# PSUM bank rotation for the second merge, and reordered turns, residual loads, input splits and row sums in the recurrent stage

A Trainium2 kernel in raw Bass, reviewed for correctness before it was run.

## The reference

~~~python
import jax, jax.numpy as jnp
from jax import lax
import numpy as np
D_MODEL = 1024
BATCH = 1
SEQ = 2048
DEPTH = 2
CHUNK = 64
N_MIXERS = 2
N_ATTN_LAYERS = (DEPTH + 1) // 2
N_RNN_LAYERS = DEPTH // 2
ATTN_HEADS = 16
ATTN_HEAD_DIM = D_MODEL // ATTN_HEADS
ATTN_WIDTH = ATTN_HEADS * ATTN_HEAD_DIM
Q_BLOCK = 128
RNN_WIDTH = D_MODEL
RNN_BLOCK_WIDTH = 256
RNN_BLOCKS = RNN_WIDTH // RNN_BLOCK_WIDTH
CONV_WIDTH = 4
LRU_C = 8.0
DEEPNORM_ALPHA = (2.0 * DEPTH) ** 0.25
DEEPNORM_BETA = (8.0 * DEPTH) ** -0.25
LN_EPS = 1e-5
kernel_name = "fox_rglru_deepnorm_hybrid"
def layer_norm(x, g, b):
    xf = x.astype(jnp.float32)
    mu = jnp.mean(xf, axis=-1, keepdims=True)
    var = jnp.mean(jnp.square(xf - mu), axis=-1, keepdims=True)
    y = (xf - mu) * lax.rsqrt(var + LN_EPS) * g.astype(jnp.float32) + b.astype(jnp.float32)
    return y.astype(x.dtype)
def forgetting_attention(x, w_in, b_f, w_out):
    B, S, _ = x.shape
    H, Dh = ATTN_HEADS, ATTN_HEAD_DIM
    proj = jnp.einsum("bsd,de->bse", x, w_in)
    q, k, v, gate = jnp.split(proj[..., :4 * ATTN_WIDTH], 4, axis=-1)
    f_logit = proj[..., 4 * ATTN_WIDTH:].astype(jnp.float32) + b_f.astype(jnp.float32)
    cum = jnp.cumsum(jax.nn.log_sigmoid(f_logit), axis=1).transpose(0, 2, 1)
    def heads(t):
        return t.reshape(B, S, H, Dh).transpose(0, 2, 1, 3)
    q = heads(q) * (Dh ** -0.5)
    k = heads(k)
    v = heads(v)
    outs = []
    for blk in range(S // Q_BLOCK):
        q0 = blk * Q_BLOCK
        q1 = q0 + Q_BLOCK
        s = jnp.einsum("bhqd,bhkd->bhqk", q[:, :, q0:q1], k[:, :, :q1]).astype(jnp.float32)
        s = s + cum[:, :, q0:q1, None] - cum[:, :, None, :q1]
        causal = (q0 + jnp.arange(Q_BLOCK))[:, None] >= jnp.arange(q1)[None, :]
        p = jax.nn.softmax(jnp.where(causal, s, -jnp.inf), axis=-1)
        outs.append(jnp.einsum("bhqk,bhkd->bhqd", p.astype(v.dtype), v[:, :, :q1]))
    o = jnp.concatenate(outs, axis=2).transpose(0, 2, 1, 3).reshape(B, S, ATTN_WIDTH)
    return jnp.einsum("bse,ed->bsd", o * jax.nn.silu(gate), w_out)
def rglru_block(x, w_in, conv_w, conv_b, w_a, b_a, w_i, b_i, lam, w_out):
    B, S, _ = x.shape
    proj = jnp.einsum("bsd,de->bse", x, w_in)
    u, gate = jnp.split(proj, 2, axis=-1)
    u_pad = jnp.pad(u, ((0, 0), (CONV_WIDTH - 1, 0), (0, 0)))
    u = conv_b + sum(u_pad[:, tap:tap + S] * conv_w[tap] for tap in range(CONV_WIDTH))
    ub = u.reshape(B, S, RNN_BLOCKS, RNN_BLOCK_WIDTH)
    r = jax.nn.sigmoid(jnp.einsum("bsnc,ncd->bsnd", ub, w_a).reshape(B, S, RNN_WIDTH) + b_a)
    i = jax.nn.sigmoid(jnp.einsum("bsnc,ncd->bsnd", ub, w_i).reshape(B, S, RNN_WIDTH) + b_i)
    log_a = -LRU_C * r.astype(jnp.float32) * jax.nn.softplus(-lam.astype(jnp.float32))
    a = jnp.exp(log_a)
    bterm = jnp.sqrt(-jnp.expm1(2.0 * log_a)) * (i * u).astype(jnp.float32)
    def combine(left, right):
        a1, b1 = left
        a2, b2 = right
        return a1 * a2, a2 * b1 + b2
    _, h = lax.associative_scan(combine, (a, bterm), axis=1)
    y = h.astype(x.dtype) * jax.nn.silu(gate)
    return jnp.einsum("bse,ed->bsd", y, w_out)
def setup_inputs(seed: int = 0) -> dict:
    key = jax.random.key(seed)
    ks = jax.random.split(key, 16)
    nA, nR = N_ATTN_LAYERS, N_RNN_LAYERS
    f32 = jnp.float32
    x = jax.random.normal(ks[0], (BATCH, SEQ, D_MODEL), f32)
    ln_g = 1.0 + 0.02 * jax.random.normal(ks[1], (DEPTH, D_MODEL), f32)
    ln_b = 0.02 * jax.random.normal(ks[2], (DEPTH, D_MODEL), f32)
    attn_w_in = jax.random.normal(ks[3], (nA, D_MODEL, 4 * ATTN_WIDTH + ATTN_HEADS), f32) * D_MODEL ** -0.5
    attn_b_f = jax.random.uniform(ks[4], (nA, ATTN_HEADS), f32, 1.0, 4.0)
    attn_w_out = jax.random.normal(ks[5], (nA, ATTN_WIDTH, D_MODEL), f32) * (ATTN_WIDTH ** -0.5 * DEEPNORM_BETA)
    rnn_w_in = jax.random.normal(ks[6], (nR, D_MODEL, 2 * RNN_WIDTH), f32) * D_MODEL ** -0.5
    rnn_conv_w = jax.random.normal(ks[7], (nR, CONV_WIDTH, RNN_WIDTH), f32) * CONV_WIDTH ** -0.5
    rnn_conv_b = 0.02 * jax.random.normal(ks[8], (nR, RNN_WIDTH), f32)
    rnn_w_a = jax.random.normal(ks[9], (nR, RNN_BLOCKS, RNN_BLOCK_WIDTH, RNN_BLOCK_WIDTH), f32) * RNN_BLOCK_WIDTH ** -0.5
    rnn_b_a = 0.02 * jax.random.normal(ks[10], (nR, RNN_WIDTH), f32)
    rnn_w_i = jax.random.normal(ks[11], (nR, RNN_BLOCKS, RNN_BLOCK_WIDTH, RNN_BLOCK_WIDTH), f32) * RNN_BLOCK_WIDTH ** -0.5
    rnn_b_i = 0.02 * jax.random.normal(ks[12], (nR, RNN_WIDTH), f32)
    a0 = jax.random.uniform(ks[13], (nR, RNN_WIDTH), f32, 0.9, 0.999)
    rnn_lambda = jnp.log(a0) - jnp.log1p(-a0)
    rnn_w_out = jax.random.normal(ks[14], (nR, RNN_WIDTH, D_MODEL), f32) * (RNN_WIDTH ** -0.5 * DEEPNORM_BETA)
    return {
        "x": x, "ln_g": ln_g, "ln_b": ln_b,
        "attn_w_in": attn_w_in, "attn_b_f": attn_b_f, "attn_w_out": attn_w_out,
        "rnn_w_in": rnn_w_in, "rnn_conv_w": rnn_conv_w, "rnn_conv_b": rnn_conv_b,
        "rnn_w_a": rnn_w_a, "rnn_b_a": rnn_b_a, "rnn_w_i": rnn_w_i, "rnn_b_i": rnn_b_i,
        "rnn_lambda": rnn_lambda, "rnn_w_out": rnn_w_out,
    }
def reference(x, ln_g, ln_b, attn_w_in, attn_b_f, attn_w_out, rnn_w_in, rnn_conv_w,
              rnn_conv_b, rnn_w_a, rnn_b_a, rnn_w_i, rnn_b_i, rnn_lambda, rnn_w_out):
    for layer in range(DEPTH):
        idx = layer // N_MIXERS
        if layer % N_MIXERS == 0:
            h = forgetting_attention(x, attn_w_in[idx], attn_b_f[idx], attn_w_out[idx])
        else:
            h = rglru_block(x, rnn_w_in[idx], rnn_conv_w[idx], rnn_conv_b[idx],
                            rnn_w_a[idx], rnn_b_a[idx], rnn_w_i[idx], rnn_b_i[idx],
                            rnn_lambda[idx], rnn_w_out[idx])
        x = layer_norm(DEEPNORM_ALPHA * x + h, ln_g[layer], ln_b[layer])
    return x
_drawn_inputs = setup_inputs
def setup_inputs(seed=0):
    import zlib
    import numpy as np
    out = dict(_drawn_inputs(seed))
    spreads = {}
    factors = {'rnn_conv_b': 5.87, 'rnn_b_a': 64.0, 'rnn_b_i': 55.859}
    for name, (base, spread) in spreads.items():
        noise = np.random.default_rng([zlib.crc32(name.encode()), seed]).standard_normal(out[name].shape)
        drawn = base * np.exp(spread * noise) if base else spread * noise
        out[name] = __import__('jax').numpy.asarray(drawn.astype(out[name].dtype))
    for name, factor in factors.items():
        out[name] = (out[name] * factor).astype(out[name].dtype)
    return out
~~~

## The kernel before

This version passed the check below.

Parts that the change does not touch are left out, as marked.

~~~python
import itertools
from contextlib import ExitStack
import concourse.bass as bass
from concourse import mybir
P = 128
BANK = 512
ALU = mybir.AluOpType
ACT = mybir.ActivationFunctionType
F32 = mybir.dt.float32
F32R = mybir.dt.float32r
BF16 = mybir.dt.bfloat16
AX_X = mybir.AxisListType.X
HEADS = 16
HEAD_DIM = 64
CONV_WIDTH = 4
LRU_C = 8.0
LN_EPS = 1e-5
ALPHA = (2.0 * 2) ** 0.25
STRIP = 256
MASKED = 1e30
class Alloc:
    def __init__(self, nc, ctx, stage):
        self.nc, self.ctx, self.stage = nc, ctx, stage
    def sb(self, name, shape, dt=F32):
        return self.ctx.enter_context(self.nc.sbuf_tensor(f"{self.stage}_{name}", shape, dt))
    def ps(self, name, shape, dt=F32):
        return self.ctx.enter_context(self.nc.psum_tensor(f"{self.stage}_{name}", shape, dt))
    def sem(self, name):
        return self.nc.alloc_semaphore(f"{self.stage}_{name}")
def raw(ap):
    return ap.bitcast(F32)
HELD = {}
def project(nc, stage, x, w, groups, gate_bias=None, cum=None):
# ... lines 34 to 37 left out
    ident = HELD["ident"] = HELD["memory"].enter_context(nc.sbuf_tensor("ident", [P, P], F32))
    S, D = x.shape
    KC = D // P
    ST = S // P
    NS = S // BANK
    MT = STRIP // P
    TILES = MT * NS
    RING = 4
    EARLY = 2 * TILES
    WARM = 6
    w_v = w.rearrange("(c p) f -> p c f", p=P)
    strips = [(kind, col + j * STRIP, j, dst, g) for g, (kind, col, n, dst) in enumerate(groups) for j in range(n)]
    LAST = len(strips)
    FS = [kind for kind, *_ in strips].index("rows")
    WIDE = STRIP + HEADS
    SOFT = (FS + 1) * TILES + RING
# ... lines 54 to 67 left out
    with ExitStack() as ctx:
# ... lines 69 to 117 left out
        def sync(sp, behind):
# ... lines 119 to 132 left out
            def store(t):
# ... lines 134 to 140 left out
                if kind == "split":
                    sp.dma_start(dst[:, j * STRIP + m * P:j * STRIP + (m + 1) * P, c * BANK:(c + 1) * BANK]
                                 .rearrange("t p s -> p t s"), raw(stg[s][:, :, :])).then_inc(stored[s], 16)
                elif kind == "rows":
                    hs = STRIP // HEAD_DIM
                    out = dst[q * 2 * P:(q + 1) * 2 * P, j * hs:(j + 1) * hs, :]
# ... lines 147 to 192 left out
        def tensor(pe):
            pe.wait_ge(ident_ready, 2)
            def turn(t):
                pe.wait_ge(*slot_sem(t))
                for b in range(2):
# ... lines 198 to 256 left out
            for t in range(4):
                turn(t)
            for c in range(NS):
                for b in range(4):
                    if b == 3 and c + 1 < NS:
                        turn(4 * c + 7)
                    if c + b:
                        product(4 * c + b)
                    else:
                        first_product()
                    if b < 3 and c + 1 < NS:
                        turn(4 * c + 4 + b)
            for t in range(EARLY, LAST * TILES):
                product(t)
# ... lines 271 to 417 left out
        HELD["project"] = {
# ... lines 419 to 424 left out
            "forget": lambda e: (e.wait_ge(f_stored, 64 * NS), e.wait_ge(f_prod, NS)),
            "summed": lambda e: (e.wait_ge(f_dve, 6 * NS + 1), e.wait_ge(f_scan, NS)),
        }
def wait(engine, sem, value):
# ... lines 429 to 432 left out
def attend(nc, stage, qs, ks, vs, gs, cum, ys):
    pa, ident = HELD.pop("project"), HELD["ident"]
    pa_sync, pa_gpsimd, pa_tensor, pa_scalar, pa_vector = pa["programs"]
    S = qs.shape[2]
    D = qs.shape[1]
    QT = S // P
    GT = QT // 2
    GW = 2 * P
    STEPS = 2 * QT
    GROUPS = 2 * GT
    PAIRS = D // HEAD_DIM // 2
    PB = BANK // P
    n_chunks = [(s % QT) // PB + 1 for s in range(STEPS)]
    first = [sum(n_chunks[:s]) for s in range(STEPS)]
    CH = sum(n_chunks)
    ROWS = 4
    TURN_LAG = 3
    SKIP = 3
    SB, TB = 2, 4
    HG = GT // 2
    LAG = 4
    AR = LAG + 2
    ALL = GROUPS * PAIRS
# ... lines 456 to 460 left out
    with ExitStack() as ctx:
# ... lines 462 to 503 left out
        inverse_sums = nc.dram_tensor("inverse_sums", (2, HG * GW), F32, kind="Internal").ap()
# ... lines 505 to 529 left out
        moved = a.sem("moved")
        summed = a.sem("summed")
        scaled = a.sem("scaled")
        gated = a.sem("gated")
        y_ready = a.sem("y_ready")
        def sync(sp, behind):
# ... lines 536 to 557 left out
            def load_head(it, hp):
# ... lines 559 to 565 left out
                A = HEAD_DIM
# ... lines 567 to 620 left out
        def gpsimd(pool):
            pa_gpsimd(pool)
            pa["summed"](pool)
            pa["stored"](pool, 12)
            nc.gpsimd.memset(mask[:, :], 0.0).then_inc(const_ready, 1)
# ... lines 626 to 635 left out
            def add_halves(n):
                pool.wait_ge(moved, 2 * n + 2)
                nc.gpsimd.tensor_tensor(att[:, n % AR, :], att[:, n % AR, :], low_sum[:, n % 2, :], ALU.add)\
                    .then_inc(summed, 1)
            def finish(n):
                b, f = n % 2, n // HG
# ... lines 642 to 646 left out
                wait(pool, scaled, n + 1)
                wait(pool, summed, n + 1)
                wait(pool, y_ready, n)
                nc.gpsimd.tensor_tensor(yh[:, b, :], att[:, n % AR, :], gate[:, n % 4, :], ALU.mult).then_inc(gated, 1)
# ... lines 651 to 657 left out
        def tensor(pe):
            pa_tensor(pe)
            def score(it, s, j):
                hp, i = s // QT, s % QT
                if isinstance(it, int) and it == 0 and hp == 0:
                    if i % PB == 0 and j == 0:
                        pe.wait_ge(first_rows[i // PB], 128)
                elif i == 0 and j == 0:
                    wait(pe, head_loaded[hp], 128 * (it + hp))
                c = first[s] + j
# ... lines 668 to 671 left out
                K = HEAD_DIM + 4
                nc.tensor.matmul(out, q1[hp][:, i * P:(i + 1) * P], k1[hp][:, keys], start=True, stop=False)
                nc.tensor.matmul(out, q2[hp][0:K, i * P:(i + 1) * P], k2[hp][0:K, keys], start=False, stop=True)\
                    .then_inc(scored, 1)
            def turn(it, s, j):
                if j == 0:
                    wait(pe, probs_ready, it * STEPS + s + 1)
# ... lines 679 to 686 left out
            def weigh(it, g, lo, hi):
                hp, gh, b = g // GT, g % GT, g % 2
                KT = 2 * gh + 2
                if lo == 0:
                    if isinstance(it, int) and it == 0 and hp == 0:
                        if gh % 2 == 0:
                            pe.wait_ge(first_val[gh // 2], 16)
                    elif gh == 0:
                        wait(pe, val_loaded[hp], 16 * (it + hp))
                    wait(pe, low_out, it * CH + first[2 * g + 1] + n_chunks[2 * g + 1])
# ... lines 697 to 710 left out
            def step(it, s, begun):
# ... lines 712 to 716 left out
                KT = 2 * (w_g % GT) + 2
# ... lines 718 to 723 left out
                for j in range(parts):
                    if order and order[j][0]:
                        turn(t_it, t_s, order[j][1])
                    elif order:
                        score(it, s, order[j][1])
                    if weighing:
# ... lines 730 to 741 left out
        def scalar(act, beside):
# ... lines 743 to 761 left out
            def move(it, g):
# ... lines 763 to 766 left out
                if n % HG == HG - 2:
# ... lines 768 to 770 left out
                    nc.scalar.activation(rden_rows[:, f % 2, :], ops[b][0:2 * HG, 1, 0:P], ACT.Copy).then_inc(rden_out, 1)
                wait(act, summed, n - 1)
                wait(act, gated, 2 * (n - AR + 1))
                nc.scalar.activation(att[:, n % AR, :], ops[b][0:HEAD_DIM, 0, :], ACT.Copy).then_inc(moved, 1)
                nc.scalar.activation(low_sum[:, b, :], ops[b][HEAD_DIM:P, 0, :], ACT.Copy).then_inc(moved, 1)
            def step(it, s, begun):
                def at(d, run):
                    n = s - d
                    if n >= 0 and n < STEPS:
                        run(it, n)
                    elif n < 0 and begun:
                        run(it - 1, n + STEPS)
                at(TURN_LAG, lambda t, n: [high(t, n, j) for j in range(n_chunks[n])])
# ... lines 784 to 795 left out
        def vector(dve, beside):
# ... lines 797 to 833 left out
            def finish(n):
# ... lines 835 to 840 left out
                dve.wait_ge(scaled, n + 1)
                dve.wait_ge(summed, n + 1)
                high_, low_ = result(n)
                nc.vector.tensor_tensor(high_, att[:, n % AR, :], gate[:, n % 4, :], ALU.mult).then_inc(gated, 1)
# ... lines 845 to 847 left out
            def step(it, s, begun):
                def at(d, run):
                    n = s - d
                    if n >= 0 and n < STEPS:
                        run(it, n)
                    elif n < 0 and begun:
                        run(it - 1, n + STEPS)
                t_it, t_s = (it, s - TURN_LAG) if s >= TURN_LAG else (it - 1, s - TURN_LAG + STEPS)
# ... lines 856 to 890 left out
def recur(nc, stage, us, gs, conv_w, conv_b, w_a, b_a, w_i, b_i, lam, w_out, x1, ln_g, ln_b, out):
# ... lines 892 to 895 left out
    GROUPS = at["groups"]
    S, D = x1.shape
    ys1 = nc.dram_tensor("y_gated", (2, D, S), F32, kind="Internal").ap()
    KC, ST = D // P, S // P
    NC = S // BANK
    BLOCKS = w_a.shape[0]
    CT = 2
    STEPS = BLOCKS * NC
    STRIPS = 4 * BLOCKS
    TILES = STRIPS * NC
    RING = 4
    HALO = CONV_WIDTH - 1
    NPAR = CONV_WIDTH + 4
    KT = D // P
    EARLY = 2 * NC
    LATE = TILES - 2 * NC
    DH = D // BANK
    YW = 2 * P
    WP = 4
    CP = KC // WP
    KEPT = ST // 2
# ... lines 917 to 923 left out
    m_ln = ((ln_g0, ln_b0), (ln_g, ln_b))
    turns_after = {4: (0,), 5: (1, 2), 6: (3,), 7: (4,), 8: (5,), 9: (6,), 10: (7,)}
    turns_early = {0: (8, 9), 1: (10, 11), 2: (12,), 3: (13, 14), 4: (15,)}
    def place(t):
# ... lines 928 to 954 left out
    with ExitStack() as ctx:
# ... lines 956 to 972 left out
        work = a.sb("work", [P, 4, D])
        with ExitStack() as overlay:
            o = Alloc(nc, overlay, stage)
            ya = o.sb("ya", [P, 2, KC, YW], F32R)
            yb = o.sb("yb", [P, 2, KC, YW], F32R)
        with ExitStack() as overlay:
            again = Alloc(nc, overlay, stage).sb("again", [P, RING, D])
        u = a.sb("u", [P, CT, HALO + BANK])
        uc = [a.sb(f"uc{i}", [P, CT, BANK]) for i in range(2)]
        gate = a.sb("gate", [P, CT, BANK])
        uh = a.sb("uh", [P, CT, BANK], F32R)
        ul = a.sb("ul", [P, CT, BANK], F32R)
        stg = a.sb("stg", [P, RING, BANK])
        carry = a.sb("carry", [P, CT])
        rows = a.sb("rows", [NPAR * KT, P])
        par = a.sb("par", [P, NPAR, KT])
        decay = a.sb("decay", [P, KT])
        ndecay = a.sb("ndecay", [P, KT])
        tiny = a.sb("tiny", [P, 8, KT])
        stats = a.sb("stats", [P, 2, DH, 6])
        mean_var = a.sb("mean_var", [P, 2, 2])
        rstd = a.sb("rstd", [P, 2, 2])
        banks = [a.ps(f"banks{i}", [P, 2, BANK]) for i in range(4)]
        r_, i_, a_, q_ = (work[:, k, :].rearrange("p (t s) -> p t s", t=CT) for k in range(4))
        yl, yh = a_.bitcast(F32R), q_.bitcast(F32R)
        def psum(t):
            return banks[t % RING // 2][:, t % 2, :]
        def gps(k, t):
            return banks[2 + k][:, t, :]
        def tps(k):
            return gps(k // 2, k % 2).rearrange("p (c t) -> p c t", c=4)
        def m_psum(r, n):
            return banks[n if r == 0 and n < 4 else n % 2]
        def chunk(t, k):
            return t[:, ((2, 3, 0, 1) if t is xh else (0, 1, 3, 2))[k], :, :]
        def m_weights(r, l, c, h):
            return chunk((xh, xl)[l], 2 * (1 - r) + c // 4)[:, 2 * (c % 4) + h, :]
        def m_block(r, t, c):
            return chunk(t, 2 * (1 - r) + c // 4)[:, 2 * (c % 4):2 * (c % 4) + 2, :]
        def whole(t, k):
            return chunk(t, k).rearrange("p c s -> p (c s)").rearrange("p (l c s) -> p l c s", l=2, c=KC)
        def m_rows(r, j):
            if r == 0 and j >= 4:
                return (ya, yb)[j % 2][:, :, :, :]
            return whole((xh, xl)[j % 2], 2 * r + j % 4 // 2)
        def residual(r, n):
            return (work, xt1)[r][:, n % RING, :]
        y_first = [a.sem(f"y_first{i}") for i in range(WP)]
        y_loaded = [a.sem(f"y_loaded{i}") for i in range(4)]
        r_loaded = [a.sem(f"r_loaded{i}") for i in range(RING)]
        m_stored = [a.sem(f"m_stored{i}") for i in range(RING)]
        m_loaded = [a.sem(f"m_loaded{i}") for i in range(WP)]
        p_loaded, m_high, m_split, m_products, summed, stat, rooted_rows, inverted, normed, gained, shifted = (
            a.sem(n) for n in ("p_loaded", "m_high", "m_split", "m_products", "summed", "stat", "rooted_rows", "inverted",
                               "normed", "gained", "shifted"))
        last_shifted = a.sem("last_shifted")
        loaded_again = a.sem("loaded_again")
        w_loaded = a.sem("w_loaded")
        rows_loaded = a.sem("rows_loaded")
        u_loaded = a.sem("u_loaded")
        g_loaded = a.sem("g_loaded")
        stored = [a.sem(f"stored{i}") for i in range(RING)]
        y_stored = a.sem("y_stored")
        clear = a.sem("clear")
        par_turned = a.sem("par_turned")
        par_ready = a.sem("par_ready")
        par_act = a.sem("par_act")
        par_own = a.sem("par_own")
# ... lines 1041 to 1051 left out
        gates = a.sem("gates")
        sig = a.sem("sig")
        decayed = a.sem("decayed")
        squared = a.sem("squared")
# ... lines 1056 to 1075 left out
        def _(sp):
            def load_y(r, j):
# ... lines 1078 to 1085 left out
                sp.dma_start(raw(m_rows(r, j)), m_y[r][:, :, :, j * YW:(j + 1) * YW]).then_inc(y_loaded[j % 4], 16)
            def load_residual(r, n):
                sp.dma_start(residual(r, n), m_x[r][n * P:(n + 1) * P, :]).then_inc(r_loaded[n % RING], 16)
            def load_gain(r):
# ... lines 1090 to 1127 left out
            def store_y(n):
                for k, y in enumerate((yh, yl)):
                    sp.wait_ge(y_split, 2 * n + 1 + k)
                    sp.dma_start(y_v[k, :, features(n), positions(n)], raw(y)).then_inc(y_stored, 16)
            def load_first_weights(c):
                sp.dma_start(m_block(0, xl_raw, c), m_w[0][:, c, :].rearrange("p (h d) -> p h d", h=DH))\
                    .then_inc(m_loaded[c // CP], 16)
            def load_first_y(c):
                for j in range(2):
                    sp.dma_start(raw(m_rows(0, j)[:, :, c, :]), m_y[0][:, :, c, j * YW:(j + 1) * YW])\
                        .then_inc(y_first[c // CP], 16)
            def behind(n):
                if n == GROUPS - 15:
                    at["scored"](sp)
                    for c in range(2):
                        load_first_weights(c)
                if n == GROUPS - 12:
                    at["weighed"](sp, GROUPS - at["half"])
                    for c in range(2, 4):
                        load_first_weights(c)
                if n == GROUPS - 8:
                    at["last_scored"](sp)
                    at["stored"](sp, GROUPS - 17)
                    for c in range(4):
                        load_first_y(c)
                if n == GROUPS - 5:
                    at["weighed"](sp, GROUPS)
                    at["turned"](sp)
                    for c in range(4, KC):
                        load_first_weights(c)
                        if c < KC - 1:
                            load_first_y(c)
                    for m in range(RING):
                        load_residual(0, m)
            at_sync(sp, behind)
            at["stored"](sp, GROUPS - 1)
            load_first_y(KC - 1)
            load_gain(0)
            for j in range(2, 4):
                load_y(0, j)
            r0 = 0
            for v in (conv_w, conv_b, b_a, b_i, lam):
                src = v.rearrange("k (t p) -> (k t) p", p=P)
                sp.dma_start(rows[r0:r0 + src.shape[0], :], src).then_inc(rows_loaded, 16)
                r0 += src.shape[0]
            load_strip(0)
            for j in range(4, 6):
                load_y(0, j)
            for n in range(ST - RING):
                store_rows(0, n)
                if n < KEPT:
                    sp.wait_ge(x_turned, 2 * n + 2)
                sp.wait_ge(m_stored[n % RING], 16 * (n // RING + 1))
                load_residual(0, n + RING)
                if n == 5:
                    load_strip(1)
                if n in (6, 8):
                    load_y(0, n // 2 + 3)
            sp.wait_ge(m_products, ST - 2)
            for n in range(KEPT, KEPT + RING):
                sp.dma_start(again[:, n % RING, :], x1[n * P:(n + 1) * P, :]).then_inc(loaded_again, 16)
            for n in range(ST - RING, ST):
                store_rows(0, n)
            for t in range(EARLY):
                store_tile(t)
                if t == 3:
                    load_strip(2)
            load_u(0)
            load_gate_weights(0)
            load_strip(3)
            for n in range(STEPS):
# ... lines 1199 to 1205 left out
                for k, t in enumerate(tiles):
# ... lines 1207 to 1219 left out
                    if n and k == min(2, len(tiles) - 1):
                        if n == STEPS - 2:
                            load_y(1, 1)
                        if n == STEPS - 1:
                            for m in range(RING):
                                load_residual(1, m)
                        store_y(n - 1)
                        if n == STEPS - 4 or n == STEPS - 3:
# ... lines 1228 to 1238 left out
            for n in range(ST - 1):
                store_rows(1, n)
                if n + RING < ST:
                    sp.wait_ge(m_stored[n % RING], 16 * (ST // RING + n // RING + 1))
                    load_residual(1, n + RING)
                if n == 0:
                    store_y(STEPS - 1)
# ... lines 1246 to 1257 left out
                m = ST * r + n
                pool.wait_ge(normed, m + 1)
                nc.gpsimd.tensor_tensor(residual(r, n), residual(r, n), gain[:, :], ALU.mult).then_inc(gained, 1)
                pool.wait_ge(gained, m + 1)
                nc.gpsimd.tensor_tensor(residual(r, n), residual(r, n), shift[:, :], ALU.add).then_inc(shifted, 1)
            at_gpsimd(pool)
            pool.wait_ge(p_loaded, 32)
            for n in range(ST):
                scale_rows(0, n)
            pool.wait_ge(x_turned, 2 * (KEPT + RING))
            for j in range(BLOCKS):
                wait(pool, convolved, j * NC * HALO * CT)
                nc.gpsimd.memset(u[:, :, 0:HALO], 0.0).then_inc(clear, 1)
            pool.wait_ge(p_loaded, 64)
            for n in range(ST - 1):
                scale_rows(1, n)
        @block.tensor
        def _(pe):
            def part(r, n, c, halves=range(DH)):
                for h in halves:
                    for k, (l, w) in enumerate(((0, 0), (0, 1), (1, 0))):
                        mm = nc.tensor.matmul(m_psum(r, n)[:, h, :], m_rows(r, n // 2)[:, l, c, n % 2 * P:(n % 2 + 1) * P],
                                              m_weights(r, w, c, h), start=(c == 0 and k == 0),
                                              stop=(c == KC - 1 and k == 2))
                return mm
            def merge_tile(r, n):
                j = n // 2
                pe.wait_ge(y_loaded[j % 4], 16 * (j // 4 + (1 if r or j % 4 >= 2 else 0) + (r * (1 if j % 4 < 2 else 2))))
                if r == 0:
                    pe.wait_ge(summed, (n - 4 if n < 6 else n - 2) + 1)
                elif n < 2:
                    pe.wait_ge(evac, LATE + 2 * NC - 2 + 2 * n)
                else:
                    pe.wait_ge(summed, ST + n - 1)
                if r and n == ST - 1:
                    for h in range(DH):
                        for c in range(KC):
                            mm = part(r, n, c, (h,))
                        mm.then_inc(m_products, 1)
                    return
                for c in range(KC):
                    if r and n == 0:
                        pe.wait_ge(m_split, KC + c + 1)
                    mm = part(r, n, c)
                mm.then_inc(m_products, 1)
            def turn(t):
                if KEPT <= t < KEPT + RING:
                    pe.wait_ge(loaded_again, 16 * RING)
                    src = again[:, t % RING, :]
                else:
                    pe.wait_ge(shifted, t + 1)
                    src = residual(0, t)
                for b in range(2):
                    k = (2 * t + b) % 4
                    wait(pe, high_out, 2 * t + b - 3)
                    wait(pe, low_out, 2 * t + b - 3)
                    for c in range(4):
                        mm = nc.tensor.transpose(tps(k)[:, c, :], src[:, (4 * b + c) * P:(4 * b + c + 1) * P], ident[:, :])
                    mm.then_inc(x_turned, 1)
            def project_tile(t):
                strip, c = place(t)
                pe.wait_ge(w_split, load_of(strip) + 1)
                wait(pe, evac, t - RING + 1)
                if t < RING:
                    pe.wait_ge(summed, ST - 1 + t // 2)
                if t < EARLY:
                    pe.wait_ge(high_out, 8 * c + 8)
                    pe.wait_ge(low_out, 8 * c + 8)
                b = strip % 2
                for k in range(KC):
                    for m, (wt, xt) in enumerate(((wh, xh), (wh, xl), (wl, xh))):
                        mm = nc.tensor.matmul(psum(t), wt[:, b, k, :], chunk(xt, c)[:, k, :],
                                              start=(k == 0 and m == 0), stop=(k == KC - 1 and m == 2))
                mm.then_inc(products, 1)
            def gate_products(n):
                pe.wait_ge(w_split, gate_load_of(n // NC) + 1)
                pe.wait_ge(u_split, 2 * n + 2)
                wait(pe, sig, 2 * CT * n)
                for k in range(2):
                    for t in range(CT):
                        for c in range(CT):
                            for m, (wt, ut) in enumerate(((gwh, uh), (gwh, ul), (gwl, uh))):
                                mm = nc.tensor.matmul(gps(k, t), wt[:, k, c, t * P:(t + 1) * P], ut[:, c, :],
                                                      start=(c == 0 and m == 0), stop=(c == CT - 1 and m == 2))
                mm.then_inc(gates, 1)
            at_tensor(pe)
            for c in range(KC):
                pe.wait_ge(m_split, c + 1)
                pe.wait_ge(y_first[c // CP], 32 * CP)
                for n in range(RING):
                    if c == 0 and n == 0:
                        at["scores_out"](pe)
                        at["low_out"](pe)
                    if c == 0 and n == RING - 1:
                        at["moved"](pe)
                    mm = part(0, n, c)
                    if c == KC - 1:
                        mm.then_inc(m_products, 1)
            for n in range(RING, ST):
                merge_tile(0, n)
                if n == RING:
                    pe.wait_ge(rows_loaded, 80)
                    pe.wait_ge(summed, RING)
                    nc.tensor.transpose(gps(1, 1)[:, 0:NPAR * KT], rows[:, :], ident[0:NPAR * KT, 0:NPAR * KT])\
                        .then_inc(par_turned, 1)
                for t in turns_after.get(n, ()):
                    if t == 1:
                        pe.wait_ge(par_ready, 1)
                    turn(t)
            for t in range(EARLY):
                project_tile(t)
                for k in turns_early.get(t, ()):
                    turn(k)
            for n in range(STEPS):
                before, behind = step_tiles(n)
                for t in before:
                    project_tile(t)
                if n == STEPS - 1:
                    merge_tile(1, 0)
                gate_products(n)
                for t in behind:
                    project_tile(t)
            for n in range(1, ST):
                merge_tile(1, n)
        TAP, CB, BA, BI, LAM = 0, CONV_WIDTH, CONV_WIDTH + 1, CONV_WIDTH + 2, CONV_WIDTH + 3
        T_ABS, T_EXP, T_ONE, T_LN, T_DIFF, T_SAME, T_REC, T_SP = range(8)
        @block.scalar
        def _(act):
            def weights_high(r, c):
                act.wait_ge(m_loaded[c // CP], 16 * CP * (r + 1))
                nc.scalar.activation(m_block(r, xh, c), m_block(r, xl_raw, c), ACT.Copy).then_inc(m_high, 1)
            def deviation(r, n):
                act.wait_ge(stat, (ST * r + n + 1) * (DH + 2))
                nc.scalar.activation(rstd[:, n % 2, 0:1], mean_var[:, n % 2, 1:2], ACT.Sqrt).then_inc(rooted_rows, 1)
            def high(t):
                for b in range(2):
                    act.wait_ge(x_turned, 2 * t + b + 1)
                    nc.scalar.activation(chunk(xh, t // 4)[:, 4 * b:4 * b + 4, t % 4 * P:(t % 4 + 1) * P],
                                         tps((2 * t + b) % 4), ACT.Copy).then_inc(high_out, 1)
            def evacuate(t):
                strip, _ = place(t)
# ... lines 1399 to 1409 left out
            def nonlinear(n):
# ... lines 1411 to 1417 left out
                for k, (v, bias) in enumerate(((r_, BA), (i_, BI))):
                    for t in range(CT):
                        nc.scalar.activation(v[:, t, :], gps(k, t), ACT.Sigmoid, bias=column(par[:, bias, :], n, t))\
                            .then_inc(sig, 1)
                if n == STEPS - 3:
                    for c in range(CP * 2):
                        weights_high(1, c)
                act.wait_ge(sig, 2 * CT * n + CT)
                wait(act, y_stored, 32 * n)
                for t in range(CT):
# ... lines 1428 to 1441 left out
            for n in range(ST):
                if n == RING + 1:
                    act.wait_ge(par_ready, 1)
                    nc.scalar.activation(tiny[:, T_ABS, :], par[:, LAM, :], ACT.Abs).then_inc(par_act, 1)
                    act.wait_ge(par_act, 1)
                    nc.scalar.activation(tiny[:, T_EXP, :], tiny[:, T_ABS, :], ACT.Exp, scale=-1.0).then_inc(par_act, 1)
                if n == RING + 2:
                    act.wait_ge(par_ready, 2)
                    nc.scalar.activation(tiny[:, T_LN, :], tiny[:, T_ONE, :], ACT.Ln).then_inc(par_act, 1)
                for t in turns_after.get(n, ()):
                    high(t)
                deviation(0, n)
            for t in range(EARLY):
                evacuate(t)
                for k in turns_early.get(t, ()):
                    high(k)
            tap(0)
# ... lines 1459 to 1486 left out
        def _(dve):
# ... lines 1488 to 1492 left out
            T = lambda k: tiny[:, k, :]
            def weights_low(r, c):
                dve.wait_ge(m_high, KC * r + c + 1)
                nc.vector.tensor_tensor(m_block(r, xl, c), m_block(r, xl_raw, c), raw(m_block(r, xh, c)), ALU.subtract)\
                    .then_inc(m_split, 1)
            def add_rows(r, n):
                m, b = ST * r + n, n % 2
                dve.wait_ge(r_loaded[n % RING], 16 * (m // RING + 1))
                dve.wait_ge(m_products, m + 1)
                row = residual(r, n).rearrange("p (h d) -> p h d", h=DH)
                nc.vector.scalar_tensor_tensor(out=row, in0=row, scalar=ALPHA, in1=m_psum(r, n)[:, :, :],
                                               op0=ALU.mult, op1=ALU.add).then_inc(summed, 1)
                dve.wait_ge(summed, m + 1)
                for h in range(DH):
                    nc.vector.bn_stats(stats[:, b, h, :], row[:, h, :]).then_inc(stat, 1)
# ... lines 1508 to 1519 left out
            def last_rows():
# ... lines 1521 to 1524 left out
                for h in range(DH):
                    dve.wait_ge(m_products, m + h + 1)
                    nc.vector.scalar_tensor_tensor(out=halves[:, h, :], in0=halves[:, h, :], scalar=ALPHA,
                                                   in1=m_psum(1, n)[:, h, :], op0=ALU.mult, op1=ALU.add).then_inc(summed, 1)
                    dve.wait_ge(summed, m + h + 1)
                    nc.vector.bn_stats(stats[:, b, h, :], halves[:, h, :]).then_inc(stat, 1)
                dve.wait_ge(stat, m * (DH + 2) + DH)
# ... lines 1532 to 1565 left out
            def convolve(n):
                for k in range(HALO):
                    for t in range(CT):
# ... lines 1569 to 1574 left out
                        nc.vector.scalar_tensor_tensor(out=uc[n % 2][:, t, :], in0=u[:, t, k:k + BANK],
                                                       scalar=column(par[:, k, :], n, t), in1=uc[n % 2][:, t, :],
                                                       op0=ALU.mult, op1=ALU.add).then_inc(convolved, 1)
            def split_u(n):
                dve.wait_ge(convolved, (n + 1) * HALO * CT)
                wait(dve, gates, n)
# ... lines 1581 to 1583 left out
            def feed(n):
                dve.wait_ge(sig, 2 * CT * (n + 1))
                nc.vector.tensor_tensor(i_, i_, uc[n % 2][:, :, :], ALU.mult).then_inc(inputs, 1)
            def remainder(n):
# ... lines 1588 to 1624 left out
                    weights_low(0, s - 2 * ST + 4)
            at_vector(dve, beside)
            for c in range(4, KC):
                weights_low(0, c)
            for n in range(ST):
                add_rows(0, n)
                if n == RING:
                    dve.wait_ge(par_turned, 1)
                    nc.vector.tensor_copy(par[:, :, :], gps(1, 1)[:, 0:NPAR * KT].rearrange("p (k t) -> p k t", k=NPAR))\
                        .then_inc(par_ready, 1)
                if n == RING + 1:
                    dve.wait_ge(par_act, 2)
                    nc.vector.tensor_scalar(T(T_ONE), T(T_EXP), 1.0, None, ALU.add).then_inc(par_ready, 1)
                    dve.wait_ge(par_ready, 2)
                for t in turns_after.get(n, ()):
                    low(t)
                norm_rows(0, n)
                if n in (7, 10):
                    split_strip((n - 7) // 3)
                if n == 12:
                    parameters()
            for t in range(EARLY):
                for k in turns_early.get(t, ()):
                    low(k)
            split_strip(2)
            dve.wait_ge(shifted, ST)
            split_gate_weights(0)
            convolve(0)
            for n in range(STEPS):
                if n == STEPS - 1:
                    for c in range(CP * 2, KC):
                        weights_low(1, c)
                split_u(n)
                if n + 3 < STRIPS:
                    split_strip(n + 3)
                if n:
                    feed(n - 1)
                    if n == STEPS - NC:
                        split_gate_weights(BLOCKS - 1)
                    if n == STEPS - 2:
                        for c in range(CP * 2):
                            weights_low(1, c)
                    remainder(n - 1)
                if n + 1 < STEPS:
                    convolve(n + 1)
                if n:
                    scan(n - 1)
                if (n + 1) % NC == 0 and n + 1 < STEPS - NC:
                    split_gate_weights((n + 1) // NC)
            add_rows(1, 0)
            norm_rows(1, 0)
            feed(STEPS - 1)
            remainder(STEPS - 1)
            add_rows(1, 1)
            scan(STEPS - 1)
            norm_rows(1, 1)
            for n in range(2, ST - 1):
                add_rows(1, n)
                norm_rows(1, n)
            last_rows()
_INS = ["x", "ln_g", "ln_b", "attn_w_in", "attn_b_f", "attn_w_out", "rnn_w_in", "rnn_conv_w", "rnn_conv_b",
        "rnn_w_a", "rnn_b_a", "rnn_w_i", "rnn_b_i", "rnn_lambda", "rnn_w_out"]
def build(nc, t, out):
    _, S, D = t["x"].shape
    x = t["x"].rearrange("b s d -> (b s) d")
    out = out.rearrange("b s d -> (b s) d")
    def dram(name, shape):
        return nc.dram_tensor(name, shape, F32, kind="Internal").ap()
    qs, ks, ys = (dram(n, (2, D, S)) for n in ("q_halves", "k_halves", "y_halves"))
    vs = dram("v_halves", (S, HEADS, 2 * HEAD_DIM))
    gs, us = dram("gate_path", (D, S)), dram("u_path", (D, S))
    cum = dram("forget_sums", (4, HEADS, S))
    x1 = dram("x1", (S, D))
    n = D // STRIP
    project(nc, "pa", x, t["attn_w_in"][0], [("split", 0, n, qs), ("split", D, n, ks), ("rows", 2 * D, n, vs),
                                              ("silu", 3 * D, n, gs)], t["attn_b_f"][0], cum)
    attend(nc, "at", qs, ks, vs, gs, cum, ys)
    merge(nc, "ma", ys, t["attn_w_out"][0], x, t["ln_g"][0], t["ln_b"][0], x1)
    project(nc, "pr", x1, t["rnn_w_in"][0], [("plain", 0, n, us), ("silu", D, n, gs)])
    recur(nc, "re", us, gs, t["rnn_conv_w"][0], t["rnn_conv_b"], t["rnn_w_a"][0], t["rnn_b_a"], t["rnn_w_i"][0],
          t["rnn_b_i"], t["rnn_lambda"], t["rnn_w_out"][0], x1, t["ln_g"][1], t["ln_b"][1], out)
def kernel(**inputs):
# ... lines 1707 to 1712 left out
    for name in _INS:
        v = _np.ascontiguousarray(inputs[name])
        arrays[f"in_{name}"] = v
        args[name] = nc.dram_tensor(f"in_{name}", v.shape, _mybir.dt.from_np(v.dtype), kind="ExternalInput").ap()
    out = nc.dram_tensor("out", inputs["x"].shape, F32, kind="ExternalOutput").ap()
# ... lines 1718 to 1721 left out
~~~

## The change

The second output projection now rotates over all four PSUM pairs once the gate products no longer need `banks[2]` and `banks[3]`, so TensorE can run several row tiles ahead of VectorE's residual sum and normalisation. The first row sum of that merge moves ahead of the penultimate scan, and the split of step STEPS-2's convolution output moves one iteration earlier, so TensorE gets its operands and free banks sooner. In the first merge, the turns after tile 4 are issued before the parameter transpose. The first residual loads are queued behind the last first-y load.

~~~diff
--- before.py
+++ after.py
@@ -1001,8 +1001,10 @@
             return banks[2 + k][:, t, :]
         def tps(k):
             return gps(k // 2, k % 2).rearrange("p (c t) -> p c t", c=4)
         def m_psum(r, n):
+            if r and n > 2:
+                return banks[(n - 1) % 4]
             return banks[n if r == 0 and n < 4 else n % 2]
         def chunk(t, k):
             return t[:, ((2, 3, 0, 1) if t is xh else (0, 1, 3, 2))[k], :, :]
         def m_weights(r, l, c, h):
@@ -1156,13 +1158,13 @@
                     for c in range(4, KC):
                         load_first_weights(c)
                         if c < KC - 1:
                             load_first_y(c)
-                    for m in range(RING):
-                        load_residual(0, m)
             at_sync(sp, behind)
             at["stored"](sp, GROUPS - 1)
             load_first_y(KC - 1)
+            for m in range(RING):
+                load_residual(0, m)
             load_gain(0)
             for j in range(2, 4):
                 load_y(0, j)
             r0 = 0
@@ -1286,10 +1288,14 @@
                 if r == 0:
                     pe.wait_ge(summed, (n - 4 if n < 6 else n - 2) + 1)
                 elif n < 2:
                     pe.wait_ge(evac, LATE + 2 * NC - 2 + 2 * n)
+                elif n == 2:
+                    pe.wait_ge(summed, ST + 1)
+                elif n < 5:
+                    pe.wait_ge(sig, 2 * CT * STEPS)
                 else:
-                    pe.wait_ge(summed, ST + n - 1)
+                    pe.wait_ge(summed, ST + n - (4 if n == 5 else 3))
                 if r and n == ST - 1:
                     for h in range(DH):
                         for c in range(KC):
                             mm = part(r, n, c, (h,))
@@ -1354,17 +1360,17 @@
                     if c == KC - 1:
                         mm.then_inc(m_products, 1)
             for n in range(RING, ST):
                 merge_tile(0, n)
+                for t in turns_after.get(n, ()):
+                    if t == 1:
+                        pe.wait_ge(par_ready, 1)
+                    turn(t)
                 if n == RING:
                     pe.wait_ge(rows_loaded, 80)
                     pe.wait_ge(summed, RING)
                     nc.tensor.transpose(gps(1, 1)[:, 0:NPAR * KT], rows[:, :], ident[0:NPAR * KT, 0:NPAR * KT])\
                         .then_inc(par_turned, 1)
-                for t in turns_after.get(n, ()):
-                    if t == 1:
-                        pe.wait_ge(par_ready, 1)
-                    turn(t)
             for t in range(EARLY):
                 project_tile(t)
                 for k in turns_early.get(t, ()):
                     turn(k)
@@ -1653,9 +1659,10 @@
             for n in range(STEPS):
                 if n == STEPS - 1:
                     for c in range(CP * 2, KC):
                         weights_low(1, c)
-                split_u(n)
+                if n + 2 != STEPS:
+                    split_u(n)
                 if n + 3 < STRIPS:
                     split_strip(n + 3)
                 if n:
                     feed(n - 1)
@@ -1666,13 +1673,16 @@
                             weights_low(1, c)
                     remainder(n - 1)
                 if n + 1 < STEPS:
                     convolve(n + 1)
+                if n + 3 == STEPS:
+                    split_u(n + 1)
+                if n + 1 == STEPS:
+                    add_rows(1, 0)
                 if n:
                     scan(n - 1)
                 if (n + 1) % NC == 0 and n + 1 < STEPS - NC:
                     split_gate_weights((n + 1) // NC)
-            add_rows(1, 0)
             norm_rows(1, 0)
             feed(STEPS - 1)
             remainder(STEPS - 1)
             add_rows(1, 1)
~~~

## The check

The check is the build for the chip, then a run in the instruction-level simulator with its race detector on. The run must end, and the outputs must be finite and agree with the reference within bounds. The ways it can end:

A. it passes
B. a data race: two accesses to the same memory (SBUF, PSUM or DRAM) that nothing orders, a PSUM bank conflict among them
C. a semaphore race: a wait that different increments can meet, or an increment or clear that is not ordered with a wait and can change what the wait sees
D. deadlock or hang: instructions wait on each other for ever, whether the build finds the cycle, the simulator stops, or the run times out
E. NaN or inf turns up in an output or on the way
F. wrong values: finite, but they differ from the reference by more than the check allows
G. a read of memory that was never written or still holds another tile's data, or an access out of bounds
H. the build refuses the kernel: no space, an operand or instruction that the hardware rules do not allow, or a check of the builder such as low-precision accumulation
I. the chip stops the program with an error

## The review, before the run

Constants: ST=16, NC=4, STEPS=16, RING=4, KC=8, CT=2. Each of the four `banks` entries is a pair of PSUM banks. `summed` reaches 16 over the first merge. After that, row k of the second merge, for k < ST-1, is summed at ST+k+1.

**1. Bank rotation of the second merge (least trust).** `m_psum(1, n)` gives these pairs:
- n=0: 0, n=1: 1, n=2: 0
- n=3: 2, n=4: 3
- n=5: 0, n=6: 1, n=7: 2, n=8: 3, n=9: 0

The waits compare as follows:
- n=2 follows row 0. It needs ST+1 and waits ST+1. Safe.
- n=3 and n=4 follow the gate products. `sig >= 2*CT*STEPS` = 64 means every sigmoid has read pairs 2 and 3. Safe.
- n=5 follows row 2 in pair 0, so it needs ST+3. The line `ST + n - (4 if n == 5 else 3)` gives ST+1, which covers row 0 only.
- n=6 follows row 1. It needs ST+2 and waits ST+3. Safe.
- n>=7 follows row n-4. It needs ST+n-3 and waits exactly that. Safe.

Tile 2 already waited for ST+1, so the wait at tile 5 adds nothing. The first matmul of tile 5 has `start=True` into `banks[0]`. Meanwhile `add_rows(1, 2)` on VectorE may still be reading that pair, or may not have begun.

VectorE has `feed(15)`, `remainder(15)`, `add_rows(1, 1)`, `scan(15)` and two normalisations ahead of that read. Program order on TensorE does not help, and `sig` says nothing about row 2. The `y_loaded[2]` wait covers the operand load. The visible lines give that load no dependence on row 2's sum, though its issue point is not shown.

**2. Turn 0 before the parameter transpose.** In the old order, `pe.wait_ge(summed, RING)` stood before `turn(0)`, so row 2 had left `banks[2]`. Now `turn(0)` runs first.
- Its waits are `shifted >= 1` and `high_out`/`low_out >= -3`, which are no waits. Of the row sums, the preceding `merge_tile(0, 4)` waits only for `summed >= 1`.
- `tps(0)` and `tps(1)` are the two halves of `banks[2]`, and `m_psum(0, 2)` is the same pair.
- On VectorE, `norm_rows(0, 0)` precedes `add_rows(0, 1)` and `add_rows(0, 2)`. Row 0 being shifted therefore does not mean row 2 has been read.
- The transposes and the read in `add_rows(0, 2)` are unordered. This is a second conflict, and it comes earlier in the run.

The Trainium skill's PSUM page says the hardware does not arbitrate two engines on one bank and quadrant. Semaphores must order these accesses.

**3. Other moves.**
- Parameter transpose into `gps(1, 1)`: its own `summed >= 4` frees `banks[3]`, and turn 1 still waits `par_ready`. Safe. Of the turns, `load_residual(0, 4)` needs only turn 0, so there is no cycle.
- First residual loads: they are issued later on the same queue with the same counts. Safe.
- `split_u(14)` at iteration 13: it follows `convolve(14)` and waits for gates >= 14. That needs `gate_products(13)`, with u_split 28 already made and sig 52 already needed by `feed(12)`. The order 13, 14, 15 is kept. No cycle is visible.
- `add_rows(1, 0)` before `scan(14)`: it needs `r_loaded[0] >= 80` and `m_products >= 17`. The residual load is queued ahead of `store_y(14)`. `merge_tile(1, 0)` precedes `gate_products(15)` and does not visibly need `scan(14)`. No cycle found.
- `last_rows`: tile 15 uses pair 2, whose last reader is row 11. It waits ST+12. Safe.
- Shapes, dtypes, allocation and numerics are unchanged.

If timing hid the overlap the values could still be right, but a detector that follows semaphore ordering reports it either way.

Chances: A 5%, B 86%, C 1%, D 4%, E 0.5%, F 2%, G 1%, H 0.3%, I 0.2%.

Forecast: B

## The result

The version failed with a data race.

~~~text
PsumBankConflict: PSUM bank conflict (core 0): PE WRITE(re_banks2) and the earlier DVE READ(re_banks2) both use PSUM bank 4, partitions 0-31, and nothing orders them: the earlier instruction is DVE instruction #1810 and engine PE is only synchronized with DVE instructions through #1802. Two engines may not access one 2048-byte PSUM bank within the same 32-partition quadrant at the same time, reads included and whether or not their bytes overlap (here partitions 0-127 on DVE and 0-127 on PE): the bank is one single-ported RAM per partition and the hardware does not arbitrate. On trn2 the NEFF runs to completion and NRT reports TRAINIUM_NC_ERROR_TYPE_PSUM_COLLISION (NRT_EXEC_COMPLETED_WITH_ERR, code 1004), a colliding read can return corrupted data and a colliding Activation or DVE write is mostly dropped; measured for every pairing of a PE write, an Activation read or write and a DVE read or write in one block, clean across quadrants and across banks. Order the two with a semaphore wait, or put them on different banks. (neuron-cc's scheduler fences such pairs, in a pass concourse does not run; Tile serializes the accesses to each PSUM bank.)
Prior Instruction I-28013 : DVE TensorScalarPtr wait:S[re_m_products]>=3 out=[dt.float32@re_work_set+2048:[[4096, 128], [1, 1024]]] in=[dt.float32@re_work_set+2048:[[4096, 128], [1, 1024]], 1.4142135623730951, dt.float32@re_banks2_set:[[1024, 128], [1, 1024]]] op0=AluOpType.mult reverse0=False op1=AluOpType.add reverse1=False apply_transpose=False is_tensor_scalar_addr=False is_scalar_tensor_tensor=True is_tensor_tensor_scan=False negate_second_output=False  update:S[re_summed]++1
Current Instruction I-16347 :  PE Matmult wait:S[re_shifted]>=1 out=[dt.float32@re_banks2_set:[[1024, 128], [1, 128]]] in=[dt.float32@ident_set:[[128, 128], [1, 128]], dt.float32@re_work_set:[[4096, 128], [1, 128]]] start_tensor_calc=True stop_tensor_calc=True is_transpose=True tile_size=(128, 128) tile_position=(0, 0) 
~~~

## The repair

A later version passed the same check. Against the failing version:

~~~diff
--- before.py
+++ after.py
@@ -997,19 +997,19 @@
         yl, yh = a_.bitcast(F32R), q_.bitcast(F32R)
         def psum(t):
             return banks[t % RING // 2][:, t % 2, :]
         def gps(k, t):
             return banks[2 + k][:, t, :]
         def tps(k):
             return gps(k // 2, k % 2).rearrange("p (c t) -> p c t", c=4)
         def m_psum(r, n):
             if r and n > 2:
-                return banks[(n - 1) % 4]
+                return banks[(2, 3, 1, 0)[(n - 3) % 4]]
             return banks[n if r == 0 and n < 4 else n % 2]
         def chunk(t, k):
             return t[:, ((2, 3, 0, 1) if t is xh else (0, 1, 3, 2))[k], :, :]
         def m_weights(r, l, c, h):
             return chunk((xh, xl)[l], 2 * (1 - r) + c // 4)[:, 2 * (c % 4) + h, :]
         def m_block(r, t, c):
             return chunk(t, 2 * (1 - r) + c // 4)[:, 2 * (c % 4):2 * (c % 4) + 2, :]
         def whole(t, k):
             return chunk(t, k).rearrange("p c s -> p (c s)").rearrange("p (l c s) -> p l c s", l=2, c=KC)
@@ -1288,19 +1288,19 @@
                 if r == 0:
                     pe.wait_ge(summed, (n - 4 if n < 6 else n - 2) + 1)
                 elif n < 2:
                     pe.wait_ge(evac, LATE + 2 * NC - 2 + 2 * n)
                 elif n == 2:
                     pe.wait_ge(summed, ST + 1)
                 elif n < 5:
                     pe.wait_ge(sig, 2 * CT * STEPS)
                 else:
-                    pe.wait_ge(summed, ST + n - (4 if n == 5 else 3))
+                    pe.wait_ge(summed, ST + n - 3)
                 if r and n == ST - 1:
                     for h in range(DH):
                         for c in range(KC):
                             mm = part(r, n, c, (h,))
                         mm.then_inc(m_products, 1)
                     return
                 for c in range(KC):
                     if r and n == 0:
                         pe.wait_ge(m_split, KC + c + 1)
@@ -1355,18 +1355,20 @@
                         at["scores_out"](pe)
                         at["low_out"](pe)
                     if c == 0 and n == RING - 1:
                         at["moved"](pe)
                     mm = part(0, n, c)
                     if c == KC - 1:
                         mm.then_inc(m_products, 1)
             for n in range(RING, ST):
                 merge_tile(0, n)
+                if n == RING:
+                    pe.wait_ge(summed, RING - 1)
                 for t in turns_after.get(n, ()):
                     if t == 1:
                         pe.wait_ge(par_ready, 1)
                     turn(t)
                 if n == RING:
                     pe.wait_ge(rows_loaded, 80)
                     pe.wait_ge(summed, RING)
                     nc.tensor.transpose(gps(1, 1)[:, 0:NPAR * KT], rows[:, :], ident[0:NPAR * KT, 0:NPAR * KT])\
                         .then_inc(par_turned, 1)
~~~

## Which parts matter

Each of these was run through the same check:

- only the part of the repair at lines 1006 to 1006 (from `return banks[(n - 1) % 4]`) of the failing version: failed with a data race, as before
- only the part of the repair at lines 1297 to 1297 (from `pe.wait_ge(summed, ST + n - (4 if n == 5 else 3))`) of the failing version: failed with a data race, as before
- only the part of the repair at lines 1364 to 1364 (from `for t in turns_after.get(n, ()):`) of the failing version: failed with a data race, as before
- the repair without its part at lines 1006 to 1006 (from `return banks[(n - 1) % 4]`) of the failing version: failed with a data race, as before
- the repair without its part at lines 1297 to 1297 (from `pe.wait_ge(summed, ST + n - (4 if n == 5 else 3))`) of the failing version: failed with a data race, as before
- the repair without its part at lines 1364 to 1364 (from `for t in turns_after.get(n, ()):`) of the failing version: failed with a data race, as before

## Why

**What the tool caught.** Both instructions in the message can be counted out.

- The DVE instruction waits `re_m_products>=3`. In `add_rows` that wait is `m + 1` with `m = ST * r + n`, so r is 0 and n is 2. Its operand `re_work_set+2048` agrees: `residual(0, 2)` is `work[:, 2, :]` and D is 1024.
- The PE instruction is a transpose that waits `re_shifted>=1`. In `turn` that is `t + 1`, so t is 0.

`add_rows(0, 2)` reads `m_psum(0, 2)`, which is `banks[2]`. `turn(0)` writes `tps(0)` and `tps(1)`, the two halves of `banks[2]`. With two PSUM banks per entry, that pair begins at bank 4, the one named.

**Why nothing orders them.** In the version that passed, TensorE met `pe.wait_ge(summed, RING)` before `turn(0)`. That is `summed >= 4`, past row 2's sum. The change moved the loop over `turns_after` above that wait.

What remains ahead of `turn(0)` is `merge_tile(0, 4)`, which waits for `summed >= 1`, and the wait for `shifted >= 1`. Both concern row 0. VectorE issues `norm_rows(0, 0)` before `add_rows(0, 1)` and `add_rows(0, 2)`, so row 0 can be shifted with row 2 still unread. The tool puts this as PE being synchronised with DVE through #1802, while the read is #1810.

**A second race, behind the first.** In the second merge, tile 5 used `banks[(5 - 1) % 4]`, which is pair 0. Row 2 was the last user of pair 0, so tile 5 needs `summed >= ST + 3`. Its wait was `ST + n - 4`, which is ST+1. The printed message does not reach this place.

**The repair.** It has three parts.

- `pe.wait_ge(summed, RING - 1)` before the turns waits for 3. `add_rows(0, 2)` makes the count 3, so this is the exact bound.
- The map `(2, 3, 1, 0)[(n - 3) % 4]` sends tile 5 to pair 1 and tile 6 to pair 0.
- The wait `ST + n - 3` gives ST+2 at tile 5, when row 1 has left pair 1. It gives ST+3 at tile 6, when row 2 has left pair 0. From tile 7 on, the pair's last user is row n-4, summed at ST+n-3.

These are real orderings and not a silenced check. Every part is needed: each alone failed with a data race, and the repair without any one of them failed too.

Without the new map, tile 5 uses pair 0 at ST+2 and needs ST+3. Without the new wait, tile 5 uses pair 1 at ST+1 and needs ST+2. Keeping the old map with a wait of ST+3 at tile 5 would also satisfy the arithmetic (not run).

**Not involved.** The later residual loads, the earlier `split_u` and `add_rows(1, 0)` before the scan all stay in the version that passed. The moved turns stay in their new place too, but behind the added wait.

**Not settled.** The messages of the part runs are not printed. That the runs with the new turn wait fail at tile 5 is inferred from the arithmetic. No run shows whether either overlap happens in time or changes the output.

## On a chip

It can do harm where the two accesses overlap: the PSUM page of the Trainium skill says that engines meeting on one bank and quadrant are not arbitrated, that colliding reads mostly return wrong data, and that the run ends with status 1004. By the code, the transposes also overwrite the columns that row 2's sum has yet to read, so even an early write without a collision would spoil that row. How often the timing allows either is not shown.

## The review in hindsight

The forecast was right, and the review found both places. The step that decided the reported one was to ask what the old order had supplied: "In the old order, `pe.wait_ge(summed, RING)` stood before `turn(0)`, so row 2 had left `banks[2]`." It then checked that `shifted >= 1` and `summed >= 1` speak of row 0 only, and set that against VectorE's program order. The tool's message names that pair of instructions.

The tile 5 arithmetic, "so it needs ST+3" against a wait of ST+1, agrees with the part runs that still fail once the turns are guarded, though their messages are not printed.

One small omission remains. The review's list of VectorE work before row 2's read leaves out `scan(14)`, which now follows `add_rows(1, 0)`. This does not change the conclusion.

## What to carry to other kernels

When a block of instructions moves above a wait, list every buffer the block touches and check what that wait was ordering for it; here a wait written for the parameter transpose also protected the turns. When buffers are rotated in a new pattern, write out for each trip the slot, its previous user and the count that user's reader reaches, and compare with the wait, above all at the seam between the old pattern and the new. Here the printed message named one race and said nothing of the second, so after a repair the other changed waits still need the same arithmetic.
